# A change to a kernel

A Trainium2 kernel in raw Bass. Each change is traced through the code before it is run; then its result is given, and at the end why.

## The inputs

From the reference program:

~~~python
D_MODEL = 1024
BATCH = 1
SEQ = 128
DEPTH = 2
DEC_BATCH = 1
DEC_SEQ = 128
PAST_LEN = 128
GRID_W = 64
HEAD_DIM = 64
N_MOD = 6
RMS_EPS = 1e-6
N_ATTN_LAYERS = (DEPTH + 1) // 2
N_REC_LAYERS = DEPTH // 2
A_HEADS = D_MODEL // (2 * HEAD_DIM)
A_KV_HEADS = A_HEADS // 4
WINDOW = 128
ROPE_BASE = 10000.0
QBLK = 128
B_HEADS = D_MODEL // (2 * HEAD_DIM)
NA_ROWS = 8
NA_COLS = 16
C_DIM = D_MODEL // 2
C_SHORT = 3
C_EMB = 33
C_FFN = 64
HYENA_MIN_DECAY = math.log(1e-2) / 1.5
HYENA_MAX_DECAY = math.log(1e-2) / 0.3
D_KDIM = 128
D_VDIM = 128
D_HEADS = (D_MODEL // 2) // D_VDIM
D_CHUNK = 32
N_EXPERTS = 64
TOP_K = 8
D_EXPERT = 256
D_SHARED = 256
ROUTE_SCALE = 2.5
MOE_BLK = 128
A_Q = A_HEADS * HEAD_DIM
A_KV = A_KV_HEADS * HEAD_DIM
B_W = B_HEADS * HEAD_DIM
ATTN_SPLITS = (A_Q, A_KV, A_KV, B_W, B_W, B_W)
ATTN_IN = A_Q + 2 * A_KV + 3 * B_W
D_KTOT = D_HEADS * D_KDIM
D_VTOT = D_HEADS * D_VDIM
REC_SPLITS = (3 * C_DIM, D_KTOT, D_KTOT, D_KTOT, D_VTOT, D_VTOT)
~~~

The reference program's inputs, by name, type and shape:

~~~text
x_prompt: float32 [1, 128, 1024]
x_sample: float32 [1, 128, 1024]
cache_a_k: float32 [1, 1, 128, 2, 64]
cache_a_v: float32 [1, 1, 128, 2, 64]
cache_b_k: float32 [1, 1, 128, 8, 64]
cache_b_v: float32 [1, 1, 128, 8, 64]
state_d_fwd: float32 [1, 1, 4, 128, 128]
state_d_bwd: float32 [1, 1, 4, 128, 128]
c: float32 [1, 1024]
c_ctx: float32 [1024]
w_ada: float32 [2, 1024, 6144]
b_ada: float32 [2, 6144]
norm_mix: float32 [2, 1024]
norm_ffn: float32 [2, 1024]
w_in_attn: float32 [1, 1024, 2304]
w_out_attn: float32 [1, 1024, 1024]
sink_a: float32 [1, 8]
rpb_b: float32 [1, 8, 15, 31]
w_in_rec: float32 [1, 1024, 4096]
w_out_rec: float32 [1, 1024, 1024]
conv_w: float32 [1, 3, 1536]
conv_b: float32 [1, 1536]
filt_w1: float32 [1, 33, 64]
filt_b1: float32 [1, 64]
filt_w2: float32 [1, 64, 64]
filt_b2: float32 [1, 64]
filt_w3: float32 [1, 64, 64]
filt_b3: float32 [1, 64]
filt_freq: float32 [1, 64]
filt_w4: float32 [1, 64, 1024]
d_skip: float32 [1, 512]
lb_fwd: float32 [2, 512]
lb_bwd: float32 [2, 512]
norm_d: float32 [1, 128]
w_router: float32 [2, 1024, 64]
router_bias: float32 [2, 64]
w_gate: float32 [2, 64, 1024, 256]
w_up: float32 [2, 64, 1024, 256]
w_down: float32 [2, 64, 256, 1024]
ws_gate: float32 [2, 1024, 256]
ws_up: float32 [2, 1024, 256]
ws_down: float32 [2, 256, 1024]
final_norm: float32 [1024]
~~~

## The kernel

This version passes the check below. Parts that the changes do not touch are left out, as marked.

~~~python
from contextlib import ExitStack
import math
import numpy as np
import concourse.bass as bass
from concourse import mybir
F32 = mybir.dt.float32
BF16 = mybir.dt.bfloat16
I32 = mybir.dt.int32
U8 = mybir.dt.uint8
U32 = mybir.dt.uint32
ALU = mybir.AluOpType
ACT = mybir.ActivationFunctionType
AX = mybir.AxisListType.X
P = 128
D = 1024
KC = D // P
G = 2
# ... lines 18 to 20 left out
NE, FE = 64, 256
# ... lines 22 to 25 left out
GRID_W, NA_COLS = 64, 16
NHD = 4
LEVELS = [64, 32, 16, 8, 4, 2, 1]
MAGIC = 1.5 * 2.0 ** 23
TWO_PI = 2.0 * math.pi
# ... lines 31 to 41 stand in the diff
    out["ident"] = np.eye(P)
    def exponents(back):
        u, x = t[:, None], t[None, :]
        if back:
# ... lines 46 to 51 left out
        return np.concatenate(blocks, axis=1)
    out["expo"] = np.concatenate([exponents(False), exponents(True)], axis=1)
    out["tail"] = np.concatenate([t[:, None] > t[None, :], t[:, None] < t[None, :]], axis=1)
# ... lines 55 to 74 left out
    pos = np.stack([t // GRID_W, t % GRID_W], axis=1)
# ... lines 76 to 78 left out
    cs = np.clip(col - NA_COLS // 2, 0, GRID_W - NA_COLS)
# ... lines 80 to 85 left out
    place, at = {}, 0
# ... lines 87 to 90 left out
    return (place, np.concatenate(list(out.values()), axis=1).astype(np.float32),
            np.concatenate(masks, axis=1).astype(np.float32))
def trunk_kernel(nc, A, out, place):
# ... lines 94 to 112 left out
    J, n_jobs = {}, 0
    for name, n in stages:
        J[name] = n_jobs
        n_jobs += n
    UNITS = [(0, True, hk, 0, 4) for hk in range(2)] + [(0, False, r, 0, 4) for r in range(2)]
# ... lines 118 to 127 left out
    with ctx:
        def sb(name, shape, dt=F32):
            return ctx.enter_context(nc.sbuf_tensor(name, shape, dt))
        def sem(name):
            return ctx.enter_context(nc.semaphore(name))
# ... lines 133 to 137 left out
        hT = sb("hT", [P, KC, G * P])
        gates = sb("gates", [P, G, 2, D])
        big = sb("big", [P, 32768])
# ... lines 141 to 143 left out
        cvec = sb("cvec", [P, G, KC])
        csg = sb("csg", [P, G, KC])
        cT = sb("cT", [P, KC, GROW + 1])
        mod = sb("mod", [P, 4, KC, G])
        gain = sb("gain", [P, 4, KC])
        wr = sb("wr", [P, KC, NE])
        rbias = sb("rbias", [P, 2, NE])
        gate = sb("gate", [P, G, NE])
        rt = sb("rt", [P, G, 2, NE])
        sel = sb("sel", [P, G, NE])
        rank = sb("rank", [P, G, NE])
        csum = sb("csum", [P, G, NE])
# ... lines 156 to 163 stand in the diff
        sink = sb("sink", [P, 8])
        att_st = sb("att_st", [P, NU, 6, 4])
        fsm = sb("fsm", [64, 4])
        nd = sb("nd", [P, P])
        rows_dram = [nc.dram_tensor(f"rows{l}", [NROW, D], F32, kind="Internal").ap() for l in range(2)]
        banks = [ctx.enter_context(nc.psum_tensor(f"bank{i}", [P, 512], F32)) for i in range(8)]
        def cs(name, a=0, n=None):
            lo, hi = place[name]
            return cst[:, lo + a:(lo + a + n if n is not None else hi)]
        ident = cs("ident")
# ... lines 174 to 201 left out
        QK = hT[:, :, :].rearrange("p (b a h) t -> p b a (h t)", b=2, a=2)
        gu_slot = [big[:, k * 4096:(k + 1) * 4096].rearrange("p (a c f) -> p a c f", a=2, c=KC) for k in range(U)]
        d_slot = [big[:, 16384 + k * 2048:16384 + (k + 1) * 2048].rearrange("p (c n) -> p c n", c=2) for k in range(U)]
        acc = wk[:, 10240:12288].rearrange("p (g n) -> p g n", g=G)
        xb = wk[:, 4096:7168].bitcast(BF16).rearrange("p (g a c t) -> p g a c t", g=G, a=3, c=KC)
        hg = wk[:, 7168:7168 + 2 * KC * CAP].rearrange("p (b c t) -> p b c t", b=2, c=KC)
        sgs = wk[:, 9216:9216 + 4 * CAP].rearrange("p (b n) -> p b n", b=2)
        hs = wk[:, 9728:9728 + 4 * CAP].rearrange("p (b n) -> p b n", b=2)
        split = xn
        ys = xn
# ... lines 212 to 219 left out
        ev_done = sem("ev_done")
# ... lines 221 to 234 left out
        gu_in = [sem(f"gu_in{k}") for k in range(U)]
        d_in = [sem(f"d_in{k}") for k in range(U)]
# ... lines 237 to 239 left out
        mod_ready, gate_ready = sem("mod_ready"), sem("gate_ready")
        ssq_ready, ms_ready, rt_ready = sem("ssq_ready"), sem("ms_ready"), sem("rt_ready")
        xn_ready, x_ready = sem("xn_ready"), sem("x_ready")
        rot_ready, nab_ready = sem("rot_ready"), sem("nab_ready")
# ... lines 244 to 250 stand in the diff
        rows_out = [sem(f"rows_out{b}") for b in range(2)]
        scattered = sem("scattered")
        rows_in = [sem(f"rows_in{b}") for b in range(4)]
        flag_ready, over_done, over_free, sh_step = sem("flag_ready"), sem("over_done"), sem("over_free"), sem("sh_step")
        OV = [{k: sem(f"over{l}_{k}") for k in ("in", "gu", "sg", "step", "h", "y", "ya", "yb", "idx", "out")} for l in range(2)]
# ... lines 256 to 279 left out
        def slot(n):
# ... lines 281 to 284 left out
        def after(eng, s, n):
            if not isinstance(n, int) or n > 0:
                eng.wait_ge(s, n)
        def fill(pe, j):
            if j >= 8:
                pe.wait_ge(ev_done, j - 7)
            return banks[j % 8]
        def take(eng, j):
            eng.wait_ge(mm_done, j + 1)
            if j:
                eng.wait_ge(ev_done, j)
            return banks[j % 8]
        def drained(eng, j):
            eng.wait_ge(ev_done, j + 1)
        block = ctx.enter_context(nc.Block())
        @block.sync
        def _(sp):
            sp.dma_start(cvec[:, 0, :], A["c_ctx"].rearrange("(p c) -> p c", c=KC)).then_inc(cvec_in, 16)
            sp.dma_start(cvec[:, 1, :], A["c"].rearrange("a (p c) -> (a p) c", c=KC)).then_inc(cvec_in, 16)
            def load_tiles(a, b, early=()):
                for n in range(a, b):
                    if n >= 3 and n - 3 not in early:
                        sp.wait_ge(mm_done, tile_job[n - 3] + 1)
                    sp.dma_start(slot(n), order[n]).then_inc(wt_in[n % 3], 16)
                    if n == 0:
                        sp.dma_start(x[:, 0, :], A["x_prompt"][0]).then_inc(x_in, 16)
                        sp.dma_start(x[:, 1, :], A["x_sample"][0]).then_inc(x_in, 16)
                    if n == 1:
                        sp.dma_start(cst[:, :], A["cst"]).then_inc(cst_in, 16)
            def load_gate_up(k, wg, wu, s=None):
                for i, w in enumerate((wg, wu)):
                    sp.dma_start(gu_slot[k][:, i], w.rearrange("(p c) f -> p c f", c=KC)).then_inc(s or gu_in[k], 16)
            def load_down(k, wd, s=None):
                sp.dma_start(d_slot[k], wd.rearrange("(p c) n -> p c n", c=2)).then_inc(s or d_in[k], 16)
            def of(w, l, e):
                return A[w][l, bass.ds(e, 1)].rearrange("a k n -> (a k) n") if not isinstance(e, int) else A[w][l, e]
            for l in range(2):
                load_tiles(tiles["ada", l] + 3 * l, tiles["out", l] + 2)
                sp.wait_ge(mm_done, tile_job[tiles["out", l] + 1] + 1)
                sp.wait_ge(x_ready, 2 * l + 1)
# ... lines 325 to 331 stand in the diff
                    after(sp, gu_filled, at - U + 1)
# ... lines 333 to 352 stand in the diff
                        load_down(0, of("w_down", l, e), ov["in"])
                if l == 0:
                    load_tiles(tiles["ada", 1], tiles["ada", 1] + 1, early=range(tiles["ada", 1]))
                sp.wait_ge(over_done, l + 1)
                for n in range(G * NR):
                    g, q = n // NR, n % NR
                    src = rows_dram[l].rearrange("(t r) d -> t r d", r=NR)[g * P:(g + 1) * P, q, :]
                    sp.dma_start(rows[n], src).then_inc(rows_in[n // 4], 16)
                if l == 0:
                    load_tiles(tiles["ada", 1] + 1, tiles["ada", 1] + 3, early=range(tiles["ada", 1]))
                    sp.wait_ge(x_ready, 2)
        @block.gpsimd
        def _(pool):
            def row(src, n):
                return src.unsqueeze(0).to_broadcast([P, n])
            def after_ada(l):
                for g in range(G):
                    for i, v in enumerate((2, 5)):
                        if l and g == 0 and i == 0:
                            pool.wait_ge(x_ready, 2)
                        drained(pool, J["ada", 11, l])
                        pool.partition_broadcast(gates[:, g, i, :], adarow[GROW * g:GROW * g + 1, v * D:(v + 1) * D],
# ... lines 375 to 393 stand in the diff
                    with pool.Fori(0, NE) as e:
                        pool.wait_ge(ov["ya"], 2 * e + 2)
                        pool.wait_ge(ov["yb"], 2 * e + 2)
# ... lines 397 to 403 stand in the diff
            pool.memset(cT[:, :, :], 0.0).then_inc(c_ready, 1)
            pool.dma_start(adarow, A["b_ada"][0].unsqueeze(0).to_broadcast([GROW + 1, N_MOD * D])).then_inc(bada_in, 16)
            pool.dma_start(fw1, A["filt_w1"][0]).then_inc(filt_in, 16)
            pool.dma_start(fw2, A["filt_w2"][0]).then_inc(filt_in, 16)
            pool.dma_start(fw3, A["filt_w3"][0]).then_inc(filt_in, 16)
            for i, w in enumerate(("filt_b1", "filt_b2", "filt_b3", "filt_freq")):
                pool.dma_start(fsm[:, i:i + 1], A[w][0].unsqueeze(1), allow_slow_non_contiguous=True).then_inc(filt_in, 16)
# ... lines 411 to 429 left out
            drained(pool, J["proj0"] + 9)
# ... lines 431 to 433 left out
            pool.dma_start(adarow, A["b_ada"][1].unsqueeze(0).to_broadcast([GROW + 1, N_MOD * D])).then_inc(bada_in, 16)
# ... lines 435 to 443 left out
            for g in range(G):
                for b in range(3):
                    if n == 0:
                        drained(pool, J["proj1"] + 5)
                    pool.wait_ge(shf_zero, n + 1)
                    s, c0 = n % 2, b * 512
                    for d, lo, k in ((0, 0, 112), (0, 112, 15), (1, 0, 112), (1, 112, 15)):
                        to, of = (lo + 1, lo) if d == 0 else (lo, lo + 1)
# ... lines 452 to 475 left out
        def _(pe):
# ... lines 477 to 499 left out
            def ada(l):
# ... lines 501 to 504 left out
                for kind, i in ADA[l]:
# ... lines 506 to 528 left out
                    else:
                        pe.wait_ge(hf_ready, 4)
                        m, of = ((0, 0), (2, 1), (3, 0))[i]
# ... lines 532 to 538 left out
            def attention():
# ... lines 540 to 558 left out
                for kind, u in ATT:
                    g, is_a, half, b0, n = UNITS[u]
# ... lines 561 to 672 left out
            def positions(l):
# ... lines 674 to 680 left out
                pe.matmul(bk[:, 2 * NE:3 * NE], ones, sel[:, 1, :], start=False, stop=True).then_inc(mm_done, 1)
            def dense_gate_up(gu, done, b0=2):
                for i in range(2):
                    for f in range(2):
                        for c in range(KC):
                            w = gu[:, i, c, :].rearrange("p (j f) -> p f j", f=2)[:, f, :]
                            mm = pe.matmul(banks[b0 + i][:, f * 256:(f + 1) * 256], w, hT[:, c, :], start=(c == 0), stop=(c == KC - 1))
                mm.then_inc(done, 1)
            def dense_down(wd, done, each):
                for i in range(4):
                    g, half = i // 2, i % 2
                    for f in range(2):
                        mm = pe.matmul(banks[4 + i][:, :], hbd[:, f * 256 + g * P:f * 256 + (g + 1) * P],
                                       wd[:, f, half * 512:(half + 1) * 512], start=(f == 0), stop=(f == 1))
                    if each or i == 3:
                        mm.then_inc(done, 1)
            def shared_gate_up(l):
                drained(pe, J[f"route{l}"] + 1)
                pe.wait_ge(gu_in[0], 32 * l * (NE // U + 1) + 32)
                dense_gate_up(gu_slot[0], sh_gu, SHB[l])
            def shared_down(l):
                pe.wait_ge(sh_h, l + 1)
                pe.wait_ge(d_in[0], 16 * l * (NE // U + 1) + 16)
                pe.wait_ge(ev_done, J[f"pos{l}"] + 1)
# ... lines 705 to 788 stand in the diff
                        pe.wait_ge(ov["in"], 48 * e + 48)
                        pe.wait_ge(ov["h"], e)
                        dense_gate_up(gu_slot[0], ov["gu"])
# ... lines 792 to 794 left out
                        dense_down(d_slot[0], ov["y"], True)
            for l in range(2):
# ... lines 797 to 801 left out
                if l == 0:
                    attention()
                    ready = lambda g: drained(pe, AJ["v", NU - 1])
# ... lines 805 to 819 left out
        def _(act):
            steps = [0]
            def link(ins):
                steps[0] += 1
                ins.then_inc(act_step, 1)
                act.wait_ge(act_step, steps[0])
# ... lines 826 to 859 left out
            def softmaxes():
                for u in range(NU):
                    g, is_a, half, b0, n = UNITS[u]
# ... lines 863 to 874 left out
            def gla_gates():
# ... lines 876 to 879 left out
                for g in range(G):
# ... lines 881 to 883 left out
                    act.activation(pr[:, CF:CF + 1024], pr[:, CF:CF + 1024], ACT.Sigmoid).then_inc(sg3_ready, 1)
                    act.activation(lbt[:, 0:512] if g == 0 else ob4, pr[:, CQ:CQ + 512], ACT.Sigmoid).then_inc(sg3_ready, 1)
                    act.activation(pr[:, 1024:1536], pr[:, CG:CG + 512], ACT.Sigmoid).then_inc(sg3_ready, 1)
# ... lines 887 to 891 left out
            def gla(g):
# ... lines 893 to 895 left out
                for r in range(2):
                    for h in range(NHD):
                        for i in range(2):
                            bk = take(act, J[f"glaE{g}"] + (r * NHD + h) * 2 + i)
                            act.activation(E[:, r, h, 4 * i:4 * i + 4, :].rearrange("p l t -> p (l t)"), bk[:, :],
                                           ACT.Exp).then_inc(ev_done, 1)
                if g == 0:
                    for r in range(2):
                        bk = take(act, J["tailE"] + r)
                        act.activation(QK[:, 1, r, :], bk[:, :], ACT.Exp).then_inc(ev_done, 1)
# ... lines 906 to 909 left out
            def route(l):
                for g in range(G):
# ... lines 912 to 914 left out
                    act.activation(rt[:, g, 0, :], bk[:, 0:NE], ACT.Sigmoid).then_inc(ev_done, 1)
            def tokens(l):
                for n in range(4):
                    act.wait_ge(mm_done, J[f"tok{l}"] + n + 1)
                    bk = banks[(J[f"tok{l}"] + n) % 8]
                    act.activation(xb[:, n // 2, 0, 4 * (n % 2):4 * (n % 2) + 4, :].rearrange("p c t -> p (c t)"), bk[:, :],
                                   ACT.Copy).then_inc(split_ready, 1)
            def dense_sigmoid(s, b0=2):
                act.activation(sgd, banks[b0][:, :], ACT.Sigmoid).then_inc(s, 1)
            def experts(l):
                act.wait_ge(sh_gu, l + 1)
                dense_sigmoid(sh_sg, SHB[l])
                act.wait_ge(sh_y, l + 1)
                for half in range(2):
# ... lines 929 to 966 stand in the diff
                with act.If(act.value_load(flagi[0:1, 0:1], min_val=0, max_val=1) > 0):
                    with act.Fori(0, NE) as e:
                        act.wait_ge(ov["gu"], e + 1)
                        dense_sigmoid(ov["sg"])
                        for i in range(2):
# ... lines 972 to 974 left out
                            act.activation(ys[:, 0, i * 512:(i + 1) * 512], banks[4 + i][:, :], ACT.Copy).then_inc(ov["ya"], 1)
            act.wait_ge(cvec_in, 32)
            act.activation(csg[:, :, :], cvec[:, :, :], ACT.Sigmoid).then_inc(c_sig, 1)
            for l in range(2):
# ... lines 979 to 987 left out
                if l == 0:
                    for i in range(10):
                        n = 512 if i < 8 else 256
                        if i < G:
                            bk = take(act, J["proj0"] + i)
                            act.activation(proj[:, i, 0:512].rearrange("p (h k d) -> p k h d", k=2, d=HD),
                                           bk[:, :].rearrange("p (k h d) -> p k h d", k=2, d=HD), ACT.Copy).then_inc(ev_done, 1)
# ... lines 995 to 1015 left out
        def _(dve):
            steps = [0]
            def link(ins):
                steps[0] += 1
                ins.then_inc(dve_step, 1)
                dve.wait_ge(dve_step, steps[0])
# ... lines 1022 to 1102 left out
            def attention():
# ... lines 1104 to 1108 left out
                def scores(u):
                    g, is_a, half, b0, n = UNITS[u]
# ... lines 1111 to 1113 left out
                    if g == 1 and not is_a:
                        hs = nab.rearrange("p (b r) k -> p b r k", r=2)[:, b0:b0 + n, half, :]
# ... lines 1116 to 1123 left out
                def denominators(u):
                    g, is_a, half, b0, n = UNITS[u]
# ... lines 1126 to 1130 left out
                def values(u):
                    g, is_a, half, b0, n = UNITS[u]
# ... lines 1133 to 1135 left out
                    dve.tensor_tensor(dst, bk[:, 0:n * HD].rearrange("p (b d) -> p b d", d=HD),
                                      att_st[:, u, 5, 0:n].unsqueeze(2).to_broadcast([P, n, HD]), ALU.mult).then_inc(ev_done, 1)
                for kind, u in ATT:
                    if kind == "s":
                        scores(u)
                    elif kind == "t":
# ... lines 1142 to 1144 left out
                        dve.tensor_copy(pTbuf[:, u % 2, :], bk[:, :]).then_inc(ev_done, 1)
# ... lines 1146 to 1148 left out
            def add_out(l):
                dve.wait_ge(gate_ready, 4 * l + 4)
                for i in range(4):
# ... lines 1152 to 1154 left out
                    dve.tensor_tensor(tmp, bk[:, :], gates[:, g, 0, c], ALU.mult).then_inc(ev_done, 1)
                    drained(dve, J[f"out{l}"] + i)
                    link(dve.tensor_tensor(x[:, g, c], x[:, g, c], tmp, ALU.add))
                dve.sem_inc(x_ready, 1)
            def top8(l):
                for g in range(G):
                    drained(dve, J[f"route{l}"] + g)
# ... lines 1162 to 1166 left out
                    ins = dve.tensor_tensor(sl, sl, bi, ALU.not_equal)
                    if g == 1:
                        ins.then_inc(mask_ready, 1)
                        dve.wait_ge(mask_ready, l + 1)
                    else:
                        link(ins)
                    link(dve.tensor_tensor(gate[:, g, :], sl, sc, ALU.mult))
                    link(dve.tensor_reduce(st[:, 6:7], gate[:, g, :], AX, ALU.add))
                    link(dve.reciprocal(st[:, 7:8], st[:, 6:7]))
                    link(dve.tensor_scalar(gate[:, g, :], gate[:, g, :], st[:, 7:8], 2.5, ALU.mult, ALU.mult))
            def ranks():
                src = sel[:, :, :]
                for n, d in enumerate((1, 2, 4, 8, 16, 32)):
                    dst = (rank, csum)[n % 2][:, :, :]
                    link(dve.tensor_copy(dst[:, :, 0:d], src[:, :, 0:d]))
# ... lines 1182 to 1189 stand in the diff
                    link(dve.tensor_reduce(gate8[:, q, :], csum[:, :, :], AX, ALU.add))
            def positions(l):
# ... lines 1192 to 1200 stand in the diff
                    g, cc = n // 2, slice(4 * (n % 2), 4 * (n % 2) + 4)
                    part = [xb[:, g, a, cc, :].rearrange("p c t -> p (c t)") for a in range(3)]
                    rem = split[:, g, (n % 2) * 512:(n % 2) * 512 + 512]
                    dve.wait_ge(split_ready, 4 * l + n + 1)
                    bk = take(dve, J[f"tok{l}"] + n)
                    dve.tensor_tensor(rem, bk[:, :], part[0], ALU.subtract).then_inc(ev_done, 1)
                    drained(dve, J[f"tok{l}"] + n)
                    link(dve.tensor_copy(part[1], rem))
                    link(dve.tensor_tensor(rem, rem, part[1], ALU.subtract))
                    dve.tensor_copy(part[2], rem).then_inc(tok_ready, 1)
                dve.wait_ge(tok_ready, 4 * l + 4)
            def dense_hidden(sg, n_sg, step, n_step, done, b0=2):
                dve.wait_ge(sg, n_sg)
                dve.tensor_tensor(sgd, sgd, banks[b0][:, :], ALU.mult).then_inc(step, 1)
                dve.wait_ge(step, n_step)
                dve.tensor_tensor(hbd, sgd, banks[b0 + 1][:, :], ALU.mult).then_inc(done, 1)
            def shared_out(l):
                dve.wait_ge(sh_y, l + 1)
                for half in range(2):
                    ins = dve.tensor_copy(acc[:, 1, half * 512:(half + 1) * 512], banks[6 + half][:, :])
# ... lines 1221 to 1273 stand in the diff
                        dve.wait_ge(rows_in[(g * NR + q) // 4], 64 * (l + 1))
                        link(dve.scalar_tensor_tensor(out=acc[:, g, :], in0=rows[g * NR + q], scalar=gate8[:, q, g:g + 1],
                                                      in1=acc[:, g, :], op0=ALU.mult, op1=ALU.add))
                    link(dve.tensor_tensor(acc[:, g, :], acc[:, g, :], gates[:, g, 1, :], ALU.mult))
                    link(dve.tensor_tensor(x[:, g, :], x[:, g, :], acc[:, g, :], ALU.add))
# ... lines 1279 to 1288 stand in the diff
                    dve.tensor_scalar(over, pos[:, :, :], float(CAP) - 0.5, None, ALU.is_gt).then_inc(ov["step"], 1)
                    dve.wait_ge(ov["step"], 1)
                    dve.tensor_tensor(pos[:, :, :], rank[:, :, :], cs("tok").unsqueeze(2).to_broadcast([P, G, NE]),
                                      ALU.add).then_inc(ov["step"], 1)
                    dve.wait_ge(ov["step"], 2)
                    dve.tensor_tensor(pos[:, :, :], pos[:, :, :], over, ALU.mult).then_inc(ov["step"], 1)
                    dve.wait_ge(ov["step"], 3)
                    with dve.Fori(0, NE) as e:
# ... lines 1297 to 1303 stand in the diff
                            dve.tensor_copy(ys[:, 1, i * 512:(i + 1) * 512], banks[6 + i][:, :]).then_inc(ov["yb"], 1)
            def hyena():
                n = 0
                for g in range(G):
                    for b in range(3):
# ... lines 1309 to 1316 left out
                        for d, tap in ((0, 0), (1, 2)):
                            link(dve.tensor_tensor(shf[:, s, d, :], shf[:, s, d, :], convw[:, tap, c], ALU.mult))
                            link(dve.tensor_tensor(u, u, shf[:, s, d, :], ALU.add))
                        link(dve.tensor_tensor(u, u, convw[:, 3, c], ALU.add))
# ... lines 1321 to 1328 left out
                    dve.tensor_tensor(yi, zr[:, :], sB, ALU.mult).then_inc(ev_done, 1)
# ... lines 1330 to 1332 left out
                    dve.tensor_tensor(t, zi[:, :], sD, ALU.mult).then_inc(ev_done, 1)
                    drained(dve, j + 1)
                    dve.tensor_tensor(yi, yi, t, ALU.add).then_inc(y_spec_ready, 1)
                    y = take(dve, j + 2)
                    dve.tensor_tensor(xn[:, g, 0:512], y[:, :], proj[:, g, 0:512], ALU.mult).then_inc(ev_done, 1)
                    drained(dve, j + 2)
                dve.sem_inc(hy_done, 1)
            def gla_gates():
                dve.wait_ge(gla_in, 64)
                dve.tensor_tensor(lbt, lb1, lb0, ALU.subtract).then_inc(lbd_ready, 1)
# ... lines 1343 to 1354 left out
            def gla(g):
# ... lines 1356 to 1359 left out
                def build(lev):
# ... lines 1361 to 1368 left out
                    for dst, src, e, k in ((Q, 0, Ef, 1), (Q, 0, Eb, 0), (K, 1, Ef, 0), (K, 2, Eb, 1)):
                        ins = dve.tensor_tensor(par(dst, k), par(glaT[:, src], k), par(e, k), ALU.mult)
# ... lines 1371 to 1388 left out
                if g == 1:
                    dve.wait_ge(mm_done, J["glaS1"] + 8)
                    for r in range(2):
                        ins = dve.tensor_tensor(QK[:, 0, r, :].rearrange("p (h t) -> p h t", h=NHD), glaT[:, 0],
# ... lines 1393 to 1471 left out
~~~

## The check

Each version is built for the chip and then run in the instruction-level simulator with its race detector on. The run must end, and the outputs must be finite and agree with the reference within bounds. A version can fail by a data race, a semaphore race, a deadlock, NaN or inf, wrong values, a read of memory that it has not written, or a refusal by the build. The simulator fills memory that was never written with NaN and refuses most reads of bytes that still belong to an earlier tile. The race detector takes semaphore waits and drains, with what follows from them, as order. Queue order serves between TensorE's matmuls and transposes, except in the row-tile case below; on another engine it does not order a compute instruction's write after an earlier compute instruction's read, whatever the distance. It also counts as data races, when nothing orders them, two engines on one PSUM bank and 32-partition quadrant, reads included; two matmuls from different row tiles of one tiling mode into one bank and quadrant; and two Pool instructions in which different Q7 cores both read or both write the same 16 partitions, the cores being counted from each operand's start partition. A wait on an engine's compute instruction covers its earlier compute instructions. Most reads of SBUF or PSUM bytes last written under another tensor's name are refused, padding included.

## Change 1, to the kernel above

~~~diff
--- before.py
+++ after.py
@@ -31,11 +31,13 @@
 PI_1, PI_2 = 6.28125, 0.0019350051879882812
 PI_3 = TWO_PI - PI_1 - PI_2
 BIG = 1e30
-CAP = 48
+CAP = 128
 NR = 8
 NROW = G * P * NR
 SKIP = NROW
 U = 4
+NP = NE // 2
+V = U // 2
 def constants():
     t = np.arange(P)
     out = {}
@@ -156,8 +158,9 @@
         pos = sb("pos", [P, G, NE])
         rk = sb("rk", [P, G, NE, 2], BF16)
         gate8 = sb("gate8", [P, NR, G])
-        onehot = sb("onehot", [P, 2, G, CAP], BF16)
-        idx = sb("idx", [P, U + G], I32)
+        cnt = sb("cnt", [P, NE])
+        onehot = sb("onehot", [P, 2, 2, G, CAP], BF16)
+        idx = sb("idx", [P, 2 + G], I32)
         flag = sb("flag", [P, 2])
         flagi = sb("flagi", [P, 1], I32)
         st = sb("st", [P, 32])
@@ -244,7 +247,7 @@
         negm_ready, exp_ready, o_ready = sem("negm_ready"), sem("exp_ready"), sem("o_ready")
         split_ready, tok_ready, mask_ready = sem("split_ready"), sem("tok_ready"), sem("mask_ready")
         sh_gu, sh_sg, sh_h, sh_y, sh_out = (sem(f"sh_{k}") for k in ("gu", "sg", "h", "y", "out"))
-        oh_ready = sem("oh_ready")
+        oh_first, oh_ready = sem("oh_first"), sem("oh_ready")
         hg_filled, hga_ev, hgb_ev = sem("hg_filled"), sem("hga_ev"), sem("hgb_ev")
         gu_filled, sg_ready, hid_step, h_ready = sem("gu_filled"), sem("sg_ready"), sem("hid_step"), sem("h_ready")
         y_filled, ya_ev, yb_ev, idx_ready = sem("y_filled"), sem("ya_ev"), sem("yb_ev"), sem("idx_ready")
@@ -325,7 +328,7 @@
                 sp.wait_ge(kv_out, 64)
                 load_gate_up(0, A["ws_gate"][l], A["ws_up"][l])
                 load_down(0, A["ws_down"][l])
-                def load(e, k):
+                def load(e, p, k):
                     at = l * NE + e
                     if isinstance(e, int) and e == 0:
                         sp.wait_ge(sh_gu, l + 1)
@@ -333,20 +336,20 @@
                     load_gate_up(k, of("w_gate", l, e), of("w_up", l, e))
                     if isinstance(e, int) and e == 0:
                         sp.wait_ge(sh_y, l + 1)
-                    after(sp, y_filled, at - U + 1)
+                    after(sp, y_filled, l * NP + p - V + 1)
                     load_down(k, of("w_down", l, e))
                 for e in (1, 2, 3, 0):
-                    load(e, e)
+                    load(e, e // 2, e)
                 with sp.Fori(1, NE // U) as i:
                     for k in range(U):
-                        load(U * i + k, k)
+                        load(U * i + k, V * i + k // 2, k)
                 sp.wait_ge(flag_ready, l + 1)
                 if l == 0:
-                    sp.wait_ge(y_filled, (l + 1) * NE)
-                sp.wait_ge(ya_ev, (l + 1) * NE)
+                    sp.wait_ge(y_filled, (l + 1) * NP)
+                sp.wait_ge(ya_ev, (l + 1) * NP)
                 ov = OV[l]
                 with sp.If(sp.value_load(flagi[0:1, 0:1], min_val=0, max_val=1) > 0):
-                    sp.wait_ge(y_filled, (l + 1) * NE)
+                    sp.wait_ge(y_filled, (l + 1) * NP)
                     with sp.Fori(0, NE) as e:
                         sp.wait_ge(ov["y"], 4 * e)
                         load_gate_up(0, of("w_gate", l, e), of("w_up", l, e), ov["in"])
@@ -375,19 +378,19 @@
                                                  channels=P).then_inc(gate_ready, 1)
             bound = pool.to_reg(NROW - 1)
             def experts(l):
-                def scatter(e, b, k):
-                    at = l * NE + e
+                def scatter(p, b):
+                    at = l * NP + p
                     after(pool, ya_ev, at + 1)
                     after(pool, yb_ev, at + 1)
                     after(pool, idx_ready, at + 1)
                     pool.sem_inc(scattered, 1)
-                    pool.indirect_dma_start(rows_dram[l], bass.IndirectOffsetOnAxis(ap=idx[0:CAP, k:k + 1].bitcast(U32), axis=0),
+                    pool.indirect_dma_start(rows_dram[l], bass.IndirectOffsetOnAxis(ap=idx[0:CAP, b:b + 1].bitcast(U32), axis=0),
                                             ys[0:CAP, b, :], None, bounds_check=bound, oob_is_err=False).then_inc(rows_out[b], 16)
-                with pool.Fori(0, NE // U) as i:
-                    for k in range(U):
-                        scatter(U * i + k, k % 2, k)
+                with pool.Fori(0, NP // V) as i:
+                    for j in range(V):
+                        scatter(V * i + j, j)
                 for b in range(2):
-                    pool.wait_ge(rows_out[b], 16 * (l + 1) * NE // 2)
+                    pool.wait_ge(rows_out[b], 16 * (l + 1) * NP // 2)
                 pool.wait_ge(flag_ready, l + 1)
                 ov = OV[l]
                 with pool.If(pool.value_load(flagi[0:1, 0:1], min_val=0, max_val=1) > 0):
@@ -397,7 +400,7 @@
                         pool.wait_ge(ov["idx"], e + 1)
                         pool.sem_inc(scattered, 1)
                         for g in range(G):
-                            pool.indirect_dma_start(rows_dram[l], bass.IndirectOffsetOnAxis(ap=idx[:, U + g:U + g + 1].bitcast(U32), axis=0),
+                            pool.indirect_dma_start(rows_dram[l], bass.IndirectOffsetOnAxis(ap=idx[:, 2 + g:3 + g].bitcast(U32), axis=0),
                                                     ys[:, g, :], None, bounds_check=bound, oob_is_err=False).then_inc(ov["out"], 16)
                         pool.wait_ge(ov["out"], 32 * e + 32)
                 pool.sem_inc(over_done, 1)
@@ -705,84 +708,68 @@
                 dense_down(d_slot[0], sh_y, False)
             def experts(l):
                 extra = l + 1
-                def gather(e, b):
-                    at = l * NE + e
+                def gather(p, e, b):
+                    at = l * NP + p
                     after(pe, oh_ready, at + 1)
                     after(pe, hga_ev, at)
                     after(pe, hgb_ev, at)
                     for c in range(KC):
                         o = banks[c // 4][:, (c % 4) * CAP:(c % 4 + 1) * CAP]
                         for n in range(2 * 3):
-                            pe.matmul(o, xb[:, n // 3, n % 3, c, :], onehot[:, b, n // 3, :], start=(n == 0), stop=(n == 5))
-                    for g in range(G):
-                        mm = pe.matmul(banks[1][0:CAP, 4 * CAP:4 * CAP + 2], onehot[:, b, g, :],
-                                       rk[:, g, bass.ds(e, 1), :].rearrange("p a n -> p (a n)"), start=(g == 0), stop=(g == 1))
+                            pe.matmul(o, xb[:, n // 3, n % 3, c, :], onehot[:, b, 1, n // 3, :], start=(n == 0), stop=(n == 5))
+                    for n in range(4):
+                        g, second = n // 2, n % 2
+                        mm = pe.matmul(banks[6 + b][0:CAP, 0:2], onehot[:, b, second, g, :],
+                                       rk[:, g, bass.ds(e + second, 1), :].rearrange("p a n -> p (a n)"), start=(n == 0), stop=(n == 3))
                     mm.then_inc(hg_filled, 1)
-                def gate_up(e, b, k):
-                    at = l * NE + e
-                    after(pe, hga_ev, at + 1)
-                    after(pe, hgb_ev, at + 1)
-                    after(pe, h_ready, at - 1)
-                    arrived(gu_in[k], 32, e, k)
+                def gate_up(p, e, b, k, it):
+                    after(pe, hga_ev, l * NP + p + 1)
+                    after(pe, hgb_ev, l * NP + p + 1)
+                    after(pe, h_ready, l * NE + e - 1)
+                    arrived(gu_in[k], 32, it, k)
                     for i in range(2):
                         for f in range(2):
-                            o = banks[2 + b][:, (2 * i + f) * CAP:(2 * i + f + 1) * CAP]
+                            o = banks[2 + k % 2][:, (2 * i + f) * CAP:(2 * i + f + 1) * CAP]
                             for c in range(KC):
                                 w = gu_slot[k][:, i, c, :].rearrange("p (j f) -> p f j", f=2)[:, f, :]
                                 mm = pe.matmul(o, w, hg[:, b, c, :], start=(c == 0), stop=(c == KC - 1))
                     mm.then_inc(gu_filled, 1)
-                def down(e, b, k):
-                    at = l * NE + e
-                    after(pe, h_ready, at + 1)
-                    after(pe, ya_ev, at - 1)
-                    after(pe, yb_ev, at - 1)
-                    arrived(d_in[k], 16, e, k)
+                def down(p, j, it, back=0):
+                    at = l * NP + p
+                    after(pe, h_ready, 2 * at + 2)
+                    after(pe, ya_ev, at)
+                    after(pe, yb_ev, at)
+                    for q in range(2):
+                        arrived(d_in[2 * j + q], 16, it, 2 * j + q, back)
                     for half in range(2):
-                        for f in range(2):
-                            mm = pe.matmul(banks[4 + 2 * b + half][0:CAP, :], hs[:, b, f * CAP:(f + 1) * CAP],
-                                           d_slot[k][:, f, half * 512:(half + 1) * 512], start=(f == 0), stop=(f == 1))
+                        for n in range(4):
+                            q, f = n // 2, n % 2
+                            mm = pe.matmul(banks[4 + half][0:CAP, :], hs[:, q, f * CAP:(f + 1) * CAP],
+                                           d_slot[2 * j + q][:, f, half * 512:(half + 1) * 512], start=(n == 0), stop=(n == 3))
                     mm.then_inc(y_filled, 1)
-                def arrived(s, n, e, k):
-                    i = (e - k) // U if isinstance(e, int) else None
-                    fills = l * (NE // U) + (extra if k == 0 else 0) + 1
-                    pe.wait_ge(s, n * (i + fills) if i is not None else (e_iter[0] * n + n * fills))
-                e_iter = [None]
-                def step(e, k, first=False, last=False):
-                    if not last:
-                        gather(e + 1, (k + 1) % 2)
-                    gate_up(e, k % 2, k)
-                    if not first:
-                        if k == 0 and e_iter[0] is not None:
-                            down_prev(e)
-                        else:
-                            down(e - 1, (k + 1) % 2, (k - 1) % U)
-                def down_prev(e):
-                    at = l * NE + e - 1
-                    pe.wait_ge(h_ready, at + 1)
-                    pe.wait_ge(ya_ev, at - 1)
-                    pe.wait_ge(yb_ev, at - 1)
-                    pe.wait_ge(d_in[U - 1], e_iter[0] * 16 + 16 * (l * (NE // U)))
-                    for half in range(2):
-                        for f in range(2):
-                            mm = pe.matmul(banks[6 + half][0:CAP, :], hs[:, 1, f * CAP:(f + 1) * CAP],
-                                           d_slot[U - 1][:, f, half * 512:(half + 1) * 512], start=(f == 0), stop=(f == 1))
-                    mm.then_inc(y_filled, 1)
+                def arrived(s, n, it, k, back=0):
+                    fills = l * (NE // U) + (extra if k == 0 else 0) + 1 - back
+                    pe.wait_ge(s, it * n + n * fills)
+                def steps_of(i, first=False, last=False):
+                    for j in range(V):
+                        p, e = V * i + j, U * i + 2 * j
+                        if not (last and j == V - 1):
+                            gather(p + 1, e + 2, (j + 1) % 2)
+                        if not (first and j == 0):
+                            down(p - 1, (j - 1) % V, i, back=(1 if j == 0 else 0))
+                        for q in range(2):
+                            gate_up(p, e + q, j, 2 * j + q, i)
                 pe.wait_ge(sh_out, 2 * l + 2)
                 pe.wait_ge(tok_ready, 4 * l + 4)
-                gather(0, 0)
-                for k in range(U):
-                    step(k, k, first=(k == 0))
-                with pe.Fori(1, NE // U - 1) as i:
-                    e_iter[0] = i
-                    for k in range(U):
-                        step(U * i + k, k)
-                e_iter[0] = None
-                for k in range(U):
-                    step(NE - U + k, k, last=(k == U - 1))
-                down(NE - 1, 1, U - 1)
+                gather(0, 0, 0)
+                steps_of(0, first=True)
+                with pe.Fori(1, NP // V - 1) as i:
+                    steps_of(i)
+                steps_of(NP // V - 1, last=True)
+                down(NP - 1, V - 1, NP // V - 1)
                 pe.wait_ge(flag_ready, l + 1)
-                pe.wait_ge(ya_ev, (l + 1) * NE)
-                pe.wait_ge(yb_ev, (l + 1) * NE)
+                pe.wait_ge(ya_ev, (l + 1) * NP)
+                pe.wait_ge(yb_ev, (l + 1) * NP)
                 ov = OV[l]
                 with pe.If(pe.value_load(flagi[0:1, 0:1], min_val=0, max_val=1) > 0):
                     with pe.Fori(0, NE) as e:
@@ -929,38 +916,36 @@
                     ins = act.activation(acc[:, 0, half * 512:(half + 1) * 512], banks[4 + half][:, :], ACT.Copy)
                     if half:
                         ins.then_inc(sh_out, 1)
-                def half_a(e, b):
-                    at = l * NE + e
+                def half_a(p, b):
+                    at = l * NP + p
                     after(act, hg_filled, at + 1)
-                    after(act, gu_filled, at - 1)
+                    after(act, gu_filled, 2 * at - 2)
                     act.activation(hg[:, b, 0:4, :], banks[0][:, 0:4 * CAP].rearrange("p (c t) -> p c t", c=4),
                                    ACT.Copy).then_inc(hga_ev, 1)
-                def sig(e, b):
+                def sig(e, q):
                     after(act, gu_filled, l * NE + e + 1)
-                    act.activation(sgs[:, b, :], banks[2 + b][:, 0:2 * CAP], ACT.Sigmoid).then_inc(sg_ready, 1)
-                def rows_a(e, b, sent):
-                    after(act, y_filled, l * NE + e + 1)
+                    act.activation(sgs[:, q, :], banks[2 + q][:, 0:2 * CAP], ACT.Sigmoid).then_inc(sg_ready, 1)
+                def rows_a(p, b, sent):
+                    after(act, y_filled, l * NP + p + 1)
                     after(act, rows_out[b], sent)
-                    act.activation(ys[0:CAP, b, 0:512], banks[4 + 2 * b][0:CAP, :], ACT.Copy).then_inc(ya_ev, 1)
-                def steps_of(e0, first=False, last=False, i=None):
-                    for k in range(U):
-                        e = e0 + k
-                        if not (last and k == U - 1):
-                            half_a(e + 1, (k + 1) % 2)
-                        sig(e, k % 2)
-                        if not (first and k == 0):
-                            rows_a(e - 1, (k + 1) % 2, sent_before(e, i, k))
-                def sent_before(e, i, k):
-                    done = 16 * l * NE // 2
-                    if i is None:
-                        return done + 16 * ((e - 1) // 2)
-                    return i * (16 * U // 2) + (done + 16 * ((k - 1) // 2))
+                    act.activation(ys[0:CAP, b, 0:512], banks[4][0:CAP, :], ACT.Copy).then_inc(ya_ev, 1)
+                def sent(i, j):
+                    return i * 16 + 16 * (l * NP // 2 + j // V)
+                def steps_of(i, first=False, last=False):
+                    for j in range(V):
+                        p = V * i + j
+                        if not (last and j == V - 1):
+                            half_a(p + 1, (j + 1) % 2)
+                        if not (first and j == 0):
+                            rows_a(p - 1, (j + 1) % 2, sent(i, j - 1))
+                        for q in range(2):
+                            sig(2 * p + q, q)
                 half_a(0, 0)
                 steps_of(0, first=True)
-                with act.Fori(1, NE // U - 1) as i:
-                    steps_of(U * i, i=i)
-                steps_of(NE - U, last=True)
-                rows_a(NE - 1, 1, 16 * l * NE // 2 + 16 * ((NE - 1) // 2))
+                with act.Fori(1, NP // V - 1) as i:
+                    steps_of(i)
+                steps_of(NP // V - 1, last=True)
+                rows_a(NP - 1, V - 1, sent(NP // V - 1, V - 1))
                 act.wait_ge(flag_ready, l + 1)
                 act.wait_ge(over_free, l + 1)
                 ov = OV[l]
@@ -1182,8 +1167,12 @@
                     link(dve.tensor_tensor(dst[:, :, d:NE], src[:, :, d:NE], src[:, :, 0:NE - d], ALU.add))
                     src = dst
                 link(dve.tensor_tensor(rank[:, :, :], csum[:, :, :], sel[:, :, :], ALU.subtract))
-                link(dve.tensor_copy(rk[:, :, :, 0], cs("tok").unsqueeze(2).to_broadcast([P, G, NE])))
-                link(dve.tensor_copy(rk[:, :, :, 1], rank[:, :, :]))
+                r4 = rank[:, :, :].rearrange("p g (a q) -> p g a q", q=2)
+                k4 = rk[:, :, :, :].rearrange("p g (a q) n -> p g a q n", q=2)
+                link(dve.memset(rk[:, :, :, :], 0.0))
+                link(dve.tensor_copy(k4[:, :, :, 1, 0], cs("tok").unsqueeze(2).to_broadcast([P, G, NP])))
+                link(dve.tensor_copy(k4[:, :, :, 1, 1], r4[:, :, :, 1]))
+                link(dve.tensor_tensor(k4[:, :, :, 0, 1], r4[:, :, :, 0], r4[:, :, :, 1], ALU.subtract))
                 for q in range(NR):
                     link(dve.tensor_scalar(csum[:, :, :], rank[:, :, :], float(q), None, ALU.is_equal))
                     link(dve.tensor_tensor(csum[:, :, :], csum[:, :, :], gate[:, :, :], ALU.mult))
@@ -1192,9 +1181,16 @@
                 bk = take(dve, J[f"pos{l}"])
                 link(dve.scalar_tensor_tensor(out=pos[:, :, :], in0=bk[:, 0:2 * NE].rearrange("p (g e) -> p g e", g=G), scalar=1.0,
                                               in1=sel[:, :, :], op0=ALU.add, op1=ALU.mult))
+                dve.tensor_copy(cnt[:, :], bk[:, 2 * NE:3 * NE]).then_inc(ev_done, 1)
+                drained(dve, J[f"pos{l}"])
+                def of(t, q):
+                    return t.rearrange("p g (a q) -> p g a q", q=2)[:, :, :, q]
+                first = cnt[:, :].rearrange("p (a q) -> p a q", q=2)[:, :, 0].unsqueeze(1).to_broadcast([P, G, NP])
+                link(dve.tensor_tensor(csum[:, :, 0:NP], of(sel[:, :, :], 1), first, ALU.mult))
+                link(dve.tensor_tensor(of(pos[:, :, :], 1), of(pos[:, :, :], 1), csum[:, :, 0:NP], ALU.add))
                 link(dve.tensor_scalar(pos[:, :, :], pos[:, :, :], 1.0, None, ALU.subtract))
-                dve.tensor_reduce(flag[:, 0:1], bk[:, 2 * NE:3 * NE], AX, ALU.max).then_inc(ev_done, 1)
-                dve.wait_ge(ev_done, J[f"pos{l}"] + 1)
+                link(dve.tensor_reduce(csum[:, 0, 0:NP], cnt[:, :].rearrange("p (a q) -> p a q", q=2), AX, ALU.add))
+                link(dve.tensor_reduce(flag[:, 0:1], csum[:, 0, 0:NP], AX, ALU.max))
                 dve.tensor_scalar(flagi[:, :], flag[:, 0:1], float(CAP), None, ALU.is_gt).then_inc(flag_ready, 1)
             def tokens(l):
                 for n in range(4):
@@ -1221,53 +1217,60 @@
                     if half:
                         ins.then_inc(sh_out, 1)
             def experts(l):
-                def columns(e, b):
-                    at = l * NE + e
+                def columns(p, e, b):
+                    at = l * NP + p
                     after(dve, hg_filled, at - 1)
                     for g in range(G):
-                        ins = dve.tensor_scalar(onehot[:, b, g, :], cs("slot"), pos[:, g, bass.ds(e, 1)], None, ALU.is_equal)
+                        ins = dve.tensor_scalar(onehot[:, b, 0, g, :], cs("slot"), pos[:, g, bass.ds(e, 1)], None, ALU.is_equal)
+                    ins.then_inc(oh_first, 1)
+                    after(dve, oh_first, at + 1)
+                    for g in range(G):
+                        ins = dve.scalar_tensor_tensor(out=onehot[:, b, 1, g, :], in0=cs("slot"), scalar=pos[:, g, bass.ds(e + 1, 1)],
+                                                       in1=onehot[:, b, 0, g, :], op0=ALU.is_equal, op1=ALU.add)
                     ins.then_inc(oh_ready, 1)
-                def half_b(e, b, k, sent):
-                    at = l * NE + e
+                def half_b(p, b, sent):
+                    at = l * NP + p
                     after(dve, hg_filled, at + 1)
-                    after(dve, gu_filled, at - 1)
+                    after(dve, gu_filled, 2 * at - 2)
                     after(dve, rows_out[b], sent)
-                    dve.tensor_scalar(idx[0:CAP, k:k + 1], banks[1][0:CAP, 4 * CAP:4 * CAP + 1], idx_hi[:, 0:1], float(SKIP),
+                    dve.tensor_scalar(idx[0:CAP, b:b + 1], banks[6 + b][0:CAP, 0:1], banks[6 + b][0:CAP, 1:2], float(SKIP),
                                       ALU.add, ALU.add).then_inc(idx_ready, 1)
                     dve.tensor_copy(hg[:, b, 4:8, :], banks[1][:, 0:4 * CAP].rearrange("p (c t) -> p c t", c=4)).then_inc(hgb_ev, 1)
-                idx_hi = banks[1][0:CAP, 4 * CAP + 1:4 * CAP + 2]
-                def hidden(e, b):
-                    at = l * NE + e
+                def hidden(e, q):
+                    at, bk = l * NE + e, banks[2 + q]
                     after(dve, sg_ready, at + 1)
-                    dve.tensor_tensor(sgs[:, b, :], sgs[:, b, :], banks[2 + b][:, 0:2 * CAP], ALU.mult).then_inc(hid_step, 1)
-                    after(dve, hid_step, at + 1)
-                    dve.tensor_tensor(hs[:, b, :], sgs[:, b, :], banks[2 + b][:, 2 * CAP:4 * CAP], ALU.mult).then_inc(h_ready, 1)
-                def rows_b(e, b, sent):
-                    after(dve, y_filled, l * NE + e + 1)
+                    s3 = sgs[:, q, :].rearrange("p (f t) -> p f t", f=2)
+                    dve.scalar_tensor_tensor(out=s3, in0=cs("slot").unsqueeze(1).to_broadcast([P, 2, CAP]), scalar=cnt[:, bass.ds(e - q, 1)],
+                                             in1=s3, op0=(ALU.is_lt, ALU.is_ge)[q], op1=ALU.mult).then_inc(hid_step, 1)
+                    after(dve, hid_step, 2 * at + 1)
+                    dve.tensor_tensor(sgs[:, q, :], sgs[:, q, :], bk[:, 0:2 * CAP], ALU.mult).then_inc(hid_step, 1)
+                    after(dve, hid_step, 2 * at + 2)
+                    dve.tensor_tensor(hs[:, q, :], sgs[:, q, :], bk[:, 2 * CAP:4 * CAP], ALU.mult).then_inc(h_ready, 1)
+                def rows_b(p, b, sent):
+                    after(dve, y_filled, l * NP + p + 1)
                     after(dve, rows_out[b], sent)
-                    dve.tensor_copy(ys[0:CAP, b, 512:1024], banks[5 + 2 * b][0:CAP, :]).then_inc(yb_ev, 1)
-                def sent(i, e):
-                    done = 16 * l * NE // 2 + 16 * (e // 2)
-                    return done if i is None else i * (16 * U // 2) + done
-                def steps_of(e0, first=False, last=False, i=None):
-                    for k in range(U):
-                        e = e0 + k
-                        ek = e if i is None else k
-                        if not (last and k >= U - 2):
-                            columns(e + 2, k % 2)
-                        if not (last and k == U - 1):
-                            half_b(e + 1, (k + 1) % 2, (k + 1) % U, sent(i, ek - 1))
-                        hidden(e, k % 2)
-                        if not (first and k == 0):
-                            rows_b(e - 1, (k + 1) % 2, sent(i, ek - 1))
-                columns(0, 0)
-                columns(1, 1)
-                half_b(0, 0, 0, 16 * l * NE // 2)
+                    dve.tensor_copy(ys[0:CAP, b, 512:1024], banks[5][0:CAP, :]).then_inc(yb_ev, 1)
+                def sent(i, j):
+                    return i * 16 + 16 * (l * NP // 2 + j // V)
+                def steps_of(i, first=False, last=False):
+                    for j in range(V):
+                        p = V * i + j
+                        if not last:
+                            columns(p + 2, 2 * p + 4, j)
+                        if not (last and j == V - 1):
+                            half_b(p + 1, (j + 1) % 2, sent(i, j + 1))
+                        if not (first and j == 0):
+                            rows_b(p - 1, (j + 1) % 2, sent(i, j - 1))
+                        for q in range(2):
+                            hidden(2 * p + q, q)
+                columns(0, 0, 0)
+                columns(1, 2, 1)
+                half_b(0, 0, sent(0, 0))
                 steps_of(0, first=True)
-                with dve.Fori(1, NE // U - 1) as i:
-                    steps_of(U * i, i=i)
-                steps_of(NE - U, last=True)
-                rows_b(NE - 1, 1, sent(None, NE - 1))
+                with dve.Fori(1, NP // V - 1) as i:
+                    steps_of(i)
+                steps_of(NP // V - 1, last=True)
+                rows_b(NP - 1, V - 1, sent(NP // V - 1, V - 1))
                 overflow(l)
                 for g in range(G):
                     for q in range(NR):
@@ -1279,10 +1282,10 @@
                 dve.sem_inc(x_ready, 1)
             def overflow(l):
                 ov = OV[l]
-                dve.wait_ge(yb_ev, (l + 1) * NE)
+                dve.wait_ge(yb_ev, (l + 1) * NP)
                 dve.wait_ge(flag_ready, l + 1)
                 for b in range(2):
-                    dve.wait_ge(rows_out[b], 16 * (l + 1) * NE // 2)
+                    dve.wait_ge(rows_out[b], 16 * (l + 1) * NP // 2)
                 dve.sem_inc(over_free, 1)
                 with dve.If(dve.value_load(flagi[0:1, 0:1], min_val=0, max_val=1) > 0):
                     over = csum[:, :, :]
@@ -1297,7 +1300,7 @@
                         dense_hidden(ov["sg"], e + 1, ov["step"], e + 4, ov["h"])
                         dve.wait_ge(ov["out"], 32 * e)
                         for g in range(G):
-                            ins = dve.tensor_scalar(idx[:, U + g:U + g + 1], pos[:, g, bass.ds(e, 1)], float(SKIP), None, ALU.add)
+                            ins = dve.tensor_scalar(idx[:, 2 + g:3 + g], pos[:, g, bass.ds(e, 1)], float(SKIP), None, ALU.add)
                         ins.then_inc(ov["idx"], 1)
                         for i in range(2):
                             dve.wait_ge(ov["y"], 4 * e + 3 + i)
~~~

### Trace

1. Hunks in order.
- Constants: `CAP` 48 to 128; new `NP` = 32, `V` = 2.
- SBUF: new `cnt`; `onehot` gains an axis of 2; `idx` goes from `[P, U + G]` to `[P, 2 + G]`.
- Semaphores: new `oh_first`.
- SP: the `load` waits on `y_filled` and the tail waits now count pairs.
- Pool: `scatter(p, b)` reads `idx[:, b]` and `ys[:, b]`, two pairs per trip, 16 trips.
- Overflow indices move to `idx[:, 2 + g]`.
- PE: `gather` per pair into banks 0, 1 and `6 + b`; `gate_up` into 2 and 3; `down` into 4 and 5, summing two experts.
- ACT: `half_a`, `rows_a` per pair, `sig` per expert.
- DVE `ranks`: `rk` holds tok and rank differences.
- DVE `positions`: fills `cnt`, offsets odd experts, flags by pair sum.
- DVE `experts`: `columns`, `half_b`, `hidden` with a mask, `rows_b`.
- DVE `overflow`: pair counts, `idx` offsets.

2. Space. `hg` is 2*8*128 = 2048 words, 7168 to 9216, where `sgs` starts; `sgs` is 512, ending at 9728, where `hs` starts; `hs` ends at 10240, where `acc` starts. They abut exactly. `onehot` is 2*2*2*128*2 = 2048 B against 384 B, and `cnt` adds 256 B, so named growth is about 2 KB. The total cannot be formed.

3. PSUM columns. `(c % 4) * CAP` ends at 512 and `(2 * i + f + 1) * CAP` ends at 512, each exactly one 2 KiB bank. The index columns therefore moved to `banks[6 + b][0:CAP, 0:2]`. Each accumulation group completes before the next `start` in the same bank, so the whole-bank clear of the written bits described by the Trainium skill's PSUM page does no harm.

4. Index arithmetic. The even row of `rk` is (0, rank_e - rank_{e+1}), the odd row (tok, rank_{e+1}). `onehot[:, b, 0]` marks first-expert slots and `[:, b, 1]` marks both. A first-expert slot sums to tok + rank_e, a second-expert slot to tok + rank_{e+1}, an empty slot to 0, which plus `SKIP` = `NROW` exceeds the bound `NROW - 1` and is skipped. Does an odd expert's position start after the even one's? `csum = sel * first` is added before the subtraction of 1, so yes, and unselected tokens stay at -1. The memset writes all of `rk`. Values agree.

5. Mask. `hidden(e, 0)` keeps slots below `cnt[e]`; `hidden(e, 1)` reads `cnt[e - 1]` and keeps slots at or above it. The two `hs` halves are thus disjoint and `down` may add four matmuls into one bank. Slots past both counts gather zeros and yield zero. The new chain waits `hid_step` at `2 * at + 1` and `2 * at + 2`, two increments per expert. This closes.

6. Does `hidden` overwrite `hs[:, q]` while `down(p - 1)` reads it? `rows_b(p - 1)` precedes it on DVE and waits `y_filled` for that pair; the wait covers `down`. For banks 2 and 3, `gate_up` waits `h_ready` at `l * NE + e - 1`, so expert e - 2 is finished. Banks 4 and 5 are reused only after `ya_ev` and `yb_ev` reach `at`. Closed.

7. `onehot` reuse: `columns(p + 2, ..)` waits `hg_filled` at p + 1, meaning gather p is done, the last reader of that slot. Last columns: trip i = 14 makes pairs 30 and 31, and the last trip makes none.

8. SP and PE weight slots. `load` for trip i and slot k waits `y_filled` at 2i + k//2 - 1, so the pair two earlier is down. In `down` with `back=1` at j = 0, `it` = i and `fills` drops by one, so slots 2 and 3 of trip i - 1 are awaited. The extra fill applies to slot 0 only, matching the shared expert's load. Closed.

9. ACT `rows_a(p - 1, (j + 1) % 2, sent(i, j - 1))`. At i = 1, j = 0 this is pair 1 on `b` = 1, and `sent(1, -1)` = 16 + 16 * (-1) = 0: no earlier scatter used that slot. At i = 1, j = 1 it is pair 2 on `b` = 0, asking 16: pair 0's scatter. Last, `rows_a(31, 1, ..)` asks 16 * 15 = 240, fifteen earlier scatters. Counts fit the data reuse.

10. DVE `half_b` must not overwrite `idx[0:CAP, b:b + 1]` before the earlier scatter reads it. Its wait is `after(dve, rows_out[b], sent)` with `sent(i, j + 1)`. Trip 0 with l = 0:
- `half_b(0, 0, sent(0, 0))` asks 0, no wait.
- j = 0, p = 0: `columns(2, 4, 0)`; `half_b(1, 1, sent(0, 1))` asks 16 * (1 // 2) = 0; `rows_b` is skipped by `first and j == 0`; `hidden(0, 0)`, `hidden(1, 1)`.
- j = 1, p = 1: `columns(3, 6, 1)`; `half_b(2, 0, sent(0, 2))` asks 16 * (2 // 2) = 16 on `rows_out[0]`; only afterwards `rows_b(0, 0, sent(0, 0))`.

As data protection 16 is the right number: pair 2 reuses the column that pair 0 used. Can it be reached at that point?

11. Who raises `rows_out[0]`? The printed increments are `.then_inc(rows_out[b], 16)` in `scatter`. The first is `scatter(0, 0)`, which first executes `after(pool, yb_ev, at + 1)` with at = 0, so `yb_ev` >= 1. The printed increment of `yb_ev` is in `rows_b`, and the first `rows_b` call is `rows_b(0, 0, ..)`, in the same DVE stream after `half_b(2, 0, ..)`. DVE waits in order before it can issue `rows_b(0)`. The cycle is: DVE at `rows_out[0]` >= 16, Pool at `yb_ev` >= 1, DVE's own later copy.

12. Could another path break it? `rows_a(0)` on ACT raises only `ya_ev`, and Pool needs both. The overflow scatters raise `ov["out"]` instead. The semaphore starts with nothing on it at l = 0, and 16 is a positive integer, so `after` does emit the wait. No branch on data surrounds it. The removed code asked `sent(i, ek - 1)` with four `idx` columns, so the scatter of e - 3 was enough, and its rows were copied a step earlier. Reducing `idx` to two columns moved the demand to pair p - 1, whose rows this same step has yet to copy.

13. What happens before the stop? PE completes gather 2 once `oh_ready` >= 3, `hga_ev` >= 2 and `hgb_ev` >= 2 hold; `down(0)` runs once `h_ready` >= 2; `gate_up` 2 and 3 then run. ACT copies half of pair 2 and `rows_a(0)`, then `sig`. PE in the next step waits on `hgb_ev` >= 3, which `half_b(2)` never supplies. All engines stall. In this stretch steps 2 to 7 show no unordered access: gather 1's index bank is 7, half 0 reads bank 6, and gather 2 reuses bank 6 after `hgb_ev`.

14. Build legality. `scalar_tensor_tensor` in `columns` takes SBUF inputs all from partition 0; the index op has one PSUM tensor and a PSUM pointer scalar, and the skill's PSUM page says pointer scalars do not count toward the one-input limit. Whether the constant `slot` is built from `CAP` stands in left-out lines. Nothing printed is refused.

15. Weighing: the in-order wait of step 10 against the producer chain of step 11 is met in the first trip of layer 0 on every schedule, with no dependence on data. No earlier race or wrong value was found. The forecast is a hang at `half_b(2, 0, ..)`.

Verdict before the run: it deadlocks (chance of passing: 3 in 100).

### Result

The version deadlocked.

~~~text
DeadlockException: Deadlock detected!
simulate(): machine quiescent with 49 timeline(s) still parked — deadlock:
  core 0 I-159: parked on SemWait { wait: SyncWait { sync_type: semaphore, id: 163, ant_name: Some("y_filled"), wait_mode: sem_ge_reg, wait_value: None, wait_reg: Some("SP_tmp_128") }, receive_overhead_ns: 0 }
  core 0 I-1749: parked on SemWait { wait: SyncWait { sync_type: semaphore, id: 158, ant_name: Some("hgb_ev"), wait_mode: sem_ge_reg, wait_value: None, wait_reg: Some("PE_tmp_1745") }, receive_overhead_ns: 29 }
~~~

## Trying a fix

Steps 10, 11 and 13 found this fault. The message's I-1749, parked on `hgb_ev` through `PE_tmp_1745`, is step 13's PE wait; I-159 on `y_filled` is SP behind it. `rows_b(p - 1)` must precede `half_b(p + 1)`, which keeps two `idx` columns and their protecting count.

~~~diff
--- before.py
+++ after.py
@@ -1258,8 +1258,8 @@
                         if not last:
                             columns(p + 2, 2 * p + 4, j)
+                        if not (first and j == 0):
+                            rows_b(p - 1, (j + 1) % 2, sent(i, j - 1))
                         if not (last and j == V - 1):
                             half_b(p + 1, (j + 1) % 2, sent(i, j + 1))
-                        if not (first and j == 0):
-                            rows_b(p - 1, (j + 1) % 2, sent(i, j - 1))
                         for q in range(2):
                             hidden(2 * p + q, q)
~~~

`rows_b(p - 1)` needs `down(p - 1)`, whose hidden halves and gather p + 1's inputs come from earlier steps, so `yb_ev` rises, `scatter` runs and `half_b(p + 1)` passes. ACT's `rows_a(p - 1)` depends on neither. `rows_b` still precedes `hidden`, so `hs` stays protected. All counts are unchanged, the last trip included. The remaining risk is a fault in later trips or layer 1, or an overlap in left-out buffers; it looks modest. Chance of passing: 84 in 100.

The patched version passed the check.

The run confirms that the swap removes the hang with all counts unchanged; the patched version was not run on a chip. It cures the fault, but "must precede `half_b(p + 1)`" is too strong: only the index write needs `scatter(p - 1)` done. The `hg` copy and `hidden` still stand behind that wait, so their overlap with the scatter is given up. Moving the index write alone below `rows_b` and `hidden` would be another order.

## Why change 1 failed

The rule comes from the code: a DVE wait must not need an increment that only a later instruction of the same DVE stream makes possible. Before the change, four `idx` columns let `half_b(e + 1, ...)` ask only for the scatter of e - 3, whose `rows_b` stood two steps earlier.

A chip would likely hang too (not run): the Trainium skill's hang page names unsatisfiable semaphore waits as a cause, and its PSUM page calls VectorE's queue strict FIFO.

The trace in hindsight. Steps 10 and 11 decided it, and step 13 also foresaw the PE wait.

Step 12 is false in "its rows were copied a step earlier". In the removed code `half_b(e + 1, ...)` ran in step e and `rows_b(e - 3, ...)` in step e - 2, two steps earlier; for e = 3 the copy of expert 0 was in step 1.

Step 4's "Values agree" and the doubt about `slot` in step 14 rested on left-out constants. The deadlock does not settle them; the patched version's pass, with those lines unchanged, does for this check's inputs.

To carry over. When a software-pipelined loop loses buffer slots, recompute which earlier item each reuse wait now needs, and check that this item's producers stand before the wait in the same engine's stream.
